# A change to a kernel

A Trainium2 kernel in raw Bass. Each change is traced through the code before it is run; then its result is given, and at the end why.

## The inputs

From the reference program:

~~~python
D_MODEL = 1024
BATCH = 1
SEQ = 512
DEPTH = 1
DEC_BATCH = 8
DEC_SEQ = 1
PAST_LEN = 4096
PAGE_SIZE = 128
D_MIX = D_MODEL
D_REC = D_MIX // 2
D_CONV = D_MIX - D_REC
REC_HEADS = 8
REC_HEAD_DIM = D_REC // REC_HEADS
REC_CONV_W = 4
RG_C = 8.0
CONF_CONV_W = 31
N_MEM = 256
XA_HEADS = 4
XA_HEAD_DIM = D_MODEL // XA_HEADS
N_EXPERTS = 64
TOP_K = 8
N_GROUPS = 8
TOPK_GROUPS = 4
D_EXPERT = D_MODEL // 4
D_SHARED = D_EXPERT
ROUTED_SCALE = 2.5
EXPERT_BLOCK = 128
LN_EPS = 1e-5
ALPHA = (2 * DEPTH) ** 0.25
BETA = (8 * DEPTH) ** -0.25
kernel_name = 'hymba_griffin_conformer_moe_decoder_step'
~~~

The reference program's inputs, by name, type and shape:

~~~text
x_prompt: float32 [1, 512, 1024]
x_sample: float32 [8, 1, 1024]
mem_prompt: float32 [1, 256, 1024]
state_rglru_h: float32 [1, 8, 512]
state_rglru_conv: float32 [1, 8, 3, 512]
state_dwconv: float32 [1, 8, 30, 512]
cache_mem_k: float32 [1, 8, 256, 4, 256]
cache_mem_v: float32 [1, 8, 256, 4, 256]
w_in: float32 [1, 1024, 2048]
b_in: float32 [1, 2048]
w_conv_a: float32 [1, 4, 512]
b_conv_a: float32 [1, 512]
w_rg_a: float32 [1, 8, 64, 64]
b_rg_a: float32 [1, 512]
w_rg_x: float32 [1, 8, 64, 64]
b_rg_x: float32 [1, 512]
rg_lambda: float32 [1, 512]
w_conv_b: float32 [1, 31, 512]
b_conv_b: float32 [1, 512]
ln_c_g: float32 [1, 512]
ln_c_b: float32 [1, 512]
w_out: float32 [1, 1024, 1024]
ln1_g: float32 [1, 1024]
ln1_b: float32 [1, 1024]
w_q: float32 [1, 1024, 1024]
w_k: float32 [1, 1024, 1024]
w_v: float32 [1, 1024, 1024]
w_o: float32 [1, 1024, 1024]
ln2_g: float32 [1, 1024]
ln2_b: float32 [1, 1024]
w_router: float32 [1, 1024, 64]
router_bias: float32 [1, 64]
w1_e: float32 [1, 64, 1024, 256]
w3_e: float32 [1, 64, 1024, 256]
w2_e: float32 [1, 64, 256, 1024]
w1_s: float32 [1, 1024, 256]
w3_s: float32 [1, 1024, 256]
w2_s: float32 [1, 256, 1024]
ln3_g: float32 [1, 1024]
ln3_b: float32 [1, 1024]
~~~

## The kernel

This version passes the check below. Parts that the changes do not touch are left out, as marked.

~~~python
from contextlib import ExitStack
import math
import concourse.bass as bass
from concourse import mybir
ALU = mybir.AluOpType
ACT = mybir.ActivationFunctionType
AX = mybir.AxisListType
F32 = mybir.dt.float32
I32 = mybir.dt.int32
U32 = mybir.dt.uint32
BF16 = mybir.dt.bfloat16
P = 128
D = 1024
KC = D // P
SEQ, NS = 512, 8
T = SEQ + NS
HALF = T // 2
RC = 4
TT = 5
N_MEM, XH, XD = 256, 4, 256
E, FE, TOPK = 64, 256, 8
WA, WB = 4, 31
# ... lines 23 to 27 left out
NROW = T * TOPK
FAR = 8192.0
LCAP = 64
ROUNDS = (T + CAP - LCAP + CAP - 1) // CAP
# ... lines 32 to 34 left out
PAR_SPEC = [("b_in", 16), ("w_conv_a", 16), ("b_conv_a", 4), ("b_rg_a", 4), ("b_rg_x", 4), ("rg_lambda", 4),
            ("b_conv_b", 4), ("ln_c_g", 4), ("ln_c_b", 4), ("ln1_g", 8), ("ln1_b", 8), ("ln2_g", 8), ("ln2_b", 8)]
PAR_AT = {}
_row = 0
for _n, _k in PAR_SPEC:
# ... lines 40 to 46 stand in the diff
GROUPS += [(f"ra{c}", "A") for c in range(RC)] + [(f"ri{c}", "A") for c in range(RC)]
GROUPS += [("k0", "A"), ("cmean", "V"), ("k1", "A"), ("cvar", "A"), ("kt0", "A"), ("kt1", "A"), ("hlast", "V")]
GROUPS += [(f"wo{c}", "V") for c in range(KC)] + [("mean1", "V"), ("v1a", "A"), ("var1", "A"), ("v1b", "A")]
GROUPS += [(f"q{c}", "A") for c in range(KC)] + [("qs", "A")]
ATTENTION = ["sc0", "sc1", "sc2", "pt0", "sc3", "pt1", "pt2", "pt3", "o0", "o1", "o2", "o3", "o4", "o5", "o6", "o7",
             "xa0", "xa1", "ssT", "xa2", "spT", "xa3"]
GROUPS += [(name, "V" if name[0] == "x" else "A") for name in ATTENTION]
GROUPS += [(f"xa{c}", "V") for c in range(4, KC)]
GROUPS += [("mean2a", "V"), ("var2a", "A"), ("os", "A"), ("osT", "A")]
GROUPS += [(f"xb{c}", "V") for c in range(KC)]
GROUPS += [("h1a0", "A"), ("mean2b", "V"), ("h3a0", "V"), ("var2b", "A"), ("h1b0", "A"), ("rt0", "A"),
           ("rt1", "A"), ("x20", "A"), ("rtT", "A"), ("x21", "A"), ("x22", "A")]
GROUPS += [("h3b0", "V"), ("h1a1", "A"), ("h3a1", "V"), ("h1b1", "A"), ("key", "V"), ("h3b1", "V"), ("beaten", "V"),
           ("swT", "A"), ("x23", "A"), ("sorted", "V"), ("order", "V"), ("x24", "A"), ("rank", "V"), ("count", "V")]
GROUPS += [(f"so{t}", "V") for t in range(TT)]
# ... lines 62 to 72 stand in the diff
def is_light(n):
    return n % NB in LIGHT
def lights(k):
    return len(LIGHT) * (k // NB) + sum(1 for l in LIGHT if l <= k % NB)
# ... lines 77 to 82 left out
def width(t):
    return P if t < TT - 1 else NS
def decoder_step(nc: bass.Bass, ins, outs):
    I = ins
    (o_yp, o_ys, o_hp, o_cap, o_cbp, o_mk, o_mv, o_hs, o_cas, o_cbs) = outs
    with ExitStack() as ctx:
        def sb(name, shape, dt=F32):
            return ctx.enter_context(nc.sbuf_tensor(name, shape, dt))
        def sem(name):
            return ctx.enter_context(nc.semaphore(name))
        x2_rows = nc.dram_tensor("x2_rows", [T, D], F32)
        q_rows = nc.dram_tensor("q_rows", [NS, D], F32)
        y_rows = nc.dram_tensor("y_rows", [NROW, D], F32)
        arena = sb("arena", [P, 3 * 8192])
        act_mem = sb("act_mem", [P, A_SIZE])
        kv_mem = sb("kv_mem", [P, 4096])
        mk_mem = sb("mk_mem", [P, 2048])
        ident = sb("ident", [P, P])
# ... lines 101 to 103 left out
        par = sb("par", [P, NPAR])
# ... lines 105 to 111 left out
        small = sb("small", [P, 44])
        order = sb("order", [1, E], I32)
        psum = ctx.enter_context(nc.psum_tensor("psum", [P, 4, D], F32))
# ... lines 115 to 120 left out
        xT = rows(A0, KC)
# ... lines 122 to 125 left out
        x_tok = act_mem[:, A3:A3 + TT * D].rearrange("p (t n) -> p t n", t=TT)
        raw_par = act_mem[0:P, A1:A1 + P]
        raw_wcb = act_mem[0:P, A1 + P:A1 + 2 * P]
# ... lines 129 to 152 left out
        sp = mk_mem[0:32, 1344:1600]
# ... lines 154 to 157 left out
        base = act_mem[:, A1:A1 + TT * D].rearrange("p (t n) -> p t n", t=TT)
# ... lines 159 to 180 left out
        idx_y = sb("idx_y", [P, NB], U32)
        idx_x = sb("idx_x", [P, NB], U32)
        over = sb("over", [P, 1], I32)
        ln3g, ln3b = kv_mem[:, 0:1024], kv_mem[:, 1024:2048]
        R = [kv_mem[:, 2048 + 320 * n:2368 + 320 * n].rearrange("p (t e) -> p t e", t=TT) for n in range(6)]
        score_t = kv_mem[0:E, 0:T]
# ... lines 187 to 203 left out
        slots_r = gate_w[:, 0, 2, 0:CAP]
        slots2 = gate_w[:, 0, 3, :]
        sw = kv_mem[:, 3328:3968].rearrange("p (t n) -> p t n", t=TT)
        wr = gate_w[:, 1, :, :].rearrange("p c n -> p (c n)").rearrange("p (k e) -> p k e", k=KC)
# ... lines 208 to 214 stand in the diff
            return wcb[:, c:(WB - 1) * RC:RC].unsqueeze(1).broadcast_to([P, NS, WB - 1])
        def value_cache(b):
            return cache(0, b) if b < 4 else cache(2, b - 4)
        def wslot(n):
            return arena[:, 8192 * n:8192 * n + 8192].rearrange("p (k n) -> p k n", k=KC)
        def cache(n, b):
            return arena[:, 8192 * n + 2048 * b:8192 * n + 2048 * b + 2048].rearrange("p (m n) -> p m n", m=2)
        def ew(n):
            at = 6144 * n
            return (arena[:, at:at + 4096].rearrange("p (w k n) -> p w k n", w=2, k=KC),
                    arena[:, at + 4096:at + 6144].rearrange("p (k n) -> p k n", k=2))
        q_all = arena[:, 0:NS * D].rearrange("p (b n) -> p b n", b=NS)
        w1s = arena[:, 16384:18432].rearrange("p (k n) -> p k n", k=KC)
        w3s = arena[:, 18432:20480].rearrange("p (k n) -> p k n", k=KC)
        w2s = arena[:, 20480:22528].rearrange("p (k n) -> p k n", k=2)
        s_full = sem("s_full")
        s_emA = sem("s_emA")
        s_emV = sem("s_emV")
        s_par = sem("s_par")
# ... lines 234 to 244 stand in the diff
        s_stateout = sem("s_stateout")
        s_kout = sem("s_kout")
        s_const = sem("s_const")
        s_gwz = sem("s_gwz")
        s_late = sem("s_late")
        s_v = sem("s_v")
# ... lines 251 to 278 left out
        s_val = [sem(f"s_val{n}") for n in range(NS // 2)]
# ... lines 280 to 287 left out
        s_sw = sem("s_sw")
        s_perm = sem("s_perm")
        s_selp = sem("s_selp")
# ... lines 291 to 297 stand in the diff
        m_ip = sem("m_ip")
        m_idx = sem("m_idx")
        m_iv = sem("m_iv")
# ... lines 301 to 311 left out
        m_yv = sem("m_yv")
        m_s = [sem(f"m_s{n}") for n in range(2)]
        m_z = sem("m_z")
# ... lines 315 to 322 stand in the diff
        s_sd = sem("s_sd")
        s_var = sem("s_var")
        s_res = sem("s_res")
        def emptied(eng, g):
            who = GROUPS[g][1]
            n = sum(1 for _, w in GROUPS[:g + 1] if w == who)
            eng.wait_ge(s_emA if who == "A" else s_emV, n)
        def wait_out(eng, name):
            emptied(eng, GID[name])
# ... lines 332 to 338 stand in the diff
            for name, k in spec:
                a = I[name][0]
                src = a.rearrange("j (c p) -> (j c) p", p=P) if name == "w_conv_a" else a.rearrange("(c p) -> c p", p=P)
                eng.dma_start(raw_par[PAR_AT[name]:PAR_AT[name] + k, :], src).then_inc(s, 16)
        block = ctx.enter_context(nc.Block())
# ... lines 344 to 354 stand in the diff
                sp.dma_start(wslot(slot), src.rearrange("(k p) n -> p k n", p=P)).then_inc(s_load[n], 16)
            def big_cache(n, slot, src, b0):
                for b in range(4):
                    sp.dma_start(cache(slot, b), src[0, b0 + b].rearrange("(p m) h d -> p m (h d)", m=2)).then_inc(
                        s_load[n], 16)
            big(2, 2, I["w_v"][0])
            wait_out(sp, "cb")
            sp.dma_start(mem_tok, I["mem_prompt"][0].rearrange("(m p) n -> p m n", p=P)).then_inc(s_mem, 16)
            wait_full(sp, "zs3")
            big(3, 0, I["w_k"][0])
            wait_full(sp, "zg3")
            big(4, 1, I["w_out"][0])
# ... lines 367 to 369 left out
            sp.dma_start(wr, I["w_router"][0].rearrange("(k p) e -> p k e", p=P)).then_inc(s_wr, 16)
# ... lines 371 to 376 left out
            big(5, 0, I["w_q"][0])
# ... lines 378 to 393 left out
            for b in range(NS):
                sp.dma_start(q_all[:, b, :], q_rows[b:b + 1, :].broadcast_to([P, D])).then_inc(s_qall[b // 2], 16)
            def values(b):
                sp.dma_start(value_cache(b), I["cache_mem_v"][0, b].rearrange("(p m) h d -> p m (h d)", m=2)).then_inc(
# ... lines 398 to 402 left out
            for n in range(4):
                sp.dma_start(wslot(1)[:, :, 256 * n:256 * n + 256], w_o[:, :, 256 * n:256 * n + 256]).then_inc(s_wo[n], 16)
# ... lines 405 to 407 left out
            sp.wait_ge(s_ss, NS)
# ... lines 409 to 411 left out
            sp.dma_start(w1s, I["w1_s"][0].rearrange("(k p) n -> p k n", p=P)).then_inc(s_load[8], 16)
            sp.dma_start(w3s, I["w3_s"][0].rearrange("(k p) n -> p k n", p=P)).then_inc(s_load[8], 16)
            sp.dma_start(w2s, I["w2_s"][0].rearrange("(k p) n -> p k n", p=P)).then_inc(s_load[8], 16)
            def expert(n, e, s):
                wu, wd = ew(n)
                sp.dma_start(wu[:, 0], I["w1_e"][0, e].rearrange("(p k) n -> p k n", k=KC)).then_inc(s, 16)
                sp.dma_start(wu[:, 1], I["w3_e"][0, e].rearrange("(p k) n -> p k n", k=KC)).then_inc(s, 16)
                sp.dma_start(wd, I["w2_e"][0, e].rearrange("(k p) n -> p k n", p=P)).then_inc(s, 16)
# ... lines 420 to 423 left out
            sp.dma_start(ln3g, I["ln3_g"][0].rearrange("(a n) -> a n", a=1).broadcast_to([P, D])).then_inc(s_lnw, 16)
            sp.dma_start(ln3b, I["ln3_b"][0].rearrange("(a n) -> a n", a=1).broadcast_to([P, D])).then_inc(s_lnw, 16)
# ... lines 426 to 438 left out
            n_max = sp.value_load(over[0:1, 0:1], min_val=0, max_val=T + CAP)
# ... lines 440 to 443 left out
            for p in range(2):
                sp.wait_ge(m_s[p], 16 * (E // 2))
            sp.wait_ge(s_done, 1)
# ... lines 447 to 457 stand in the diff
            sp.wait_ge(s_stateout, 16 * 2)
            sp.wait_ge(s_kout, 16 * 2)
        @block.gpsimd
        def _(gp):
            load_parameters(gp, PAR_SPEC[8:], s_par2)
            gp.memset(ident[:, :], 0.0).then_inc(s_const, 1)
            gp.dma_start(st_h, I["state_rglru_h"][0]).then_inc(s_state, 16)
            gp.dma_start(st_ca, I["state_rglru_conv"][0].rearrange("b j n -> (b j) n")).then_inc(s_state, 16)
            for r in range(2):
                gp.dma_start(st_cb[:, r, :], I["state_dwconv"][0, 4 * r:4 * r + 4].rearrange("b j n -> (b j) n")).then_inc(s_state, 16)
            gp.wait_ge(s_const, 1)
            gp.affine_select(out=ident[:, :], in_=ident[:, :], compare_op=ALU.not_equal, fill=1.0, base=0,
                             pattern=[[-1, P]], channel_multiplier=1).then_inc(s_const, 1)
            gp.memset(mean_d[:, :], 1.0 / D).then_inc(s_const, 1)
# ... lines 472 to 477 stand in the diff
                for q in range(2):
                    gp.dma_start(gate_w[64 * q:64 * q + 64, m, :, 64 * q:64 * q + 64],
                                 I[name][0].rearrange("(c q) i j -> q i c j", q=2)[q]).then_inc(s_gw, 16)
            gp.dma_start(o_cas[0, :, 0:WA - 2, :], I["state_rglru_conv"][0, :, 1:WA - 1, :]).then_inc(s_stateout, 16)
            gp.dma_start(o_cbs[0, :, 0:WB - 2, :], I["state_dwconv"][0, :, 1:WB - 1, :]).then_inc(s_stateout, 16)
            wait_out(gp, "cb")
            for c in range(RC):
                gp.tensor_tensor(cprod_b[:, c], cbT[:, c, :].rearrange("p (b j) -> p b j", b=NS), wb_row(c),
                                 ALU.mult).then_inc(s_convp, 1)
            gp.wait_ge(s_glu, RC)
            for c in range(RC):
                gp.tensor_scalar(cT[:, c, SEQ:T], gluT[:, c, SEQ:T], wb_tap(c, WB - 1), col("b_conv_b", c),
# ... lines 490 to 492 left out
            gp.iota(slots, pattern=[[1, CAP]], base=0, channel_multiplier=0, allow_small_or_imprecise_dtypes=True).then_inc(s_late, 1)
            gp.wait_ge(s_late, 2)
            gp.affine_select(out=tri, in_=tri, compare_op=ALU.is_gt, fill=0.0, base=0, pattern=[[1, P]],
                             channel_multiplier=-1).then_inc(s_late, 1)
# ... lines 497 to 501 left out
            gp.iota(row8, pattern=[[0, TT]], base=0, channel_multiplier=TOPK,
                    allow_small_or_imprecise_dtypes=True).then_inc(s_late, 1)
            gp.iota(tile8, pattern=[[TOPK * P, TT]], base=-int(FAR), channel_multiplier=0,
                    allow_small_or_imprecise_dtypes=True).then_inc(s_late, 1)
            gp.wait_ge(s_late, 7)
            gp.affine_select(out=rmask[:, 4:5], in_=rmask[:, 4:5], compare_op=ALU.is_gt, fill=0.0, base=NS,
                             pattern=[[0, 1]], channel_multiplier=-1).then_inc(s_late, 1)
            gp.affine_select(out=tri8, in_=tri8, compare_op=ALU.is_gt, fill=0.0, base=0, pattern=[[1, 8], [-1, 8]],
                             channel_multiplier=0).then_inc(s_late, 1)
            gp.dma_start(rbias, I["router_bias"][0].rearrange("(a n) -> a n", a=1).broadcast_to([P, E])).then_inc(s_rt, 16)
# ... lines 512 to 597 left out
            n_max = gp.value_load(over[0:1, 0:1], min_val=0, max_val=T + CAP)
            with gp.If(n_max > CAP):
# ... lines 600 to 603 left out
                with gp.Fori(1, E * (ROUNDS - 1) + 1) as i:
# ... lines 605 to 608 left out
                    gp.wait_ge(f_sem["ya"], i)
                    gp.wait_ge(f_sem["yv"], i)
                    gp.sem_inc(m_go, 1)
                    scatter(0, 0, f_sem["s"])
# ... lines 613 to 626 stand in the diff
                g = GID[name]
                if g >= 4:
                    emptied(pe, g - 4)
                return bank(name)
            def mm(out, lhsT, rhs, first, last):
                return pe.matmul(out, lhsT, rhs, start=first, stop=last)
            def wide(name, w, act, ks, before=None):
                ps = open_group(name)
                for n, k in enumerate(ks):
                    if before is not None:
                        before(k)
                    for h in range(2):
                        last = mm(ps[:, 512 * h:512 * h + HALF], w(k), act(k)[:, HALF * h:HALF * h + HALF],
                                  n == 0, n == len(ks) - 1)
                last.then_inc(s_full, 1)
# ... lines 642 to 665 stand in the diff
                for c in range(RC):
                    turn(ps[:, NS * c:NS * c + NS], st_h[:, c * P:(c + 1) * P], NS)
                for c in range(RC):
                    last = turn(ps[:, 32 + 24 * c:32 + 24 * c + 24], st_ca[:, c * P:(c + 1) * P], 24)
                last.then_inc(s_full, 1)
                ps = open_group("cb")
                for c in range(RC):
                    for r in range(2):
# ... lines 674 to 685 stand in the diff
                at = (j + RC) % (2 * RC)
                wide(name, lambda k: wslot(1)[:, k, at * P:(at + 1) * P], lambda k: xT[:, k, :], range(KC))
            pe.wait_ge(s_mem, 16)
            for g in range(2):
                ps = open_group(f"mt{g}")
                for c in range(4):
                    for m in range(2):
                        last = turn(ps[:, 256 * c + P * m:256 * c + P * m + P], mem_tok[:, m, (4 * g + c) * P:(4 * g + c + 1) * P])
                last.then_inc(s_full, 1)
            def memory(names, w, s, first=0):
                pe.wait_ge(s, 16)
                for m, name in enumerate(names, first):
                    ps = open_group(name)
                    for k in range(KC):
                        for n in range(2):
                            last = mm(ps[:, 512 * n:512 * n + 512], memT[:, k, m * P:(m + 1) * P],
                                      w[:, k, 512 * n:512 * n + 512], k == 0, k == KC - 1)
                    last.then_inc(s_full, 1)
            wait_out(pe, "mt1")
            memory(("v0",), wslot(2), s_load[2])
            wait_out(pe, "zu3")
            pe.wait_ge(s_glu, RC)
            ps = open_group("tails")
            for c in range(RC):
                turn(ps[0:38, c * P:(c + 1) * P], uT[:, c, T - 38:T])
            for c in range(RC):
                last = turn(ps[0:38, 512 + c * P:512 + (c + 1) * P], gluT[:, c, T - 38:T])
            last.then_inc(s_full, 1)
# ... lines 714 to 721 left out
            def norm_var(name, w, sqs, n):
                wide(name, lambda k: w[:, :], lambda k: sqs[:, k, :], range(n),
                     before=lambda k: pe.wait_ge(s_sq, norm_at[0] + k + 1))
# ... lines 725 to 732 left out
            for g in range(2):
# ... lines 734 to 737 left out
                last.then_inc(s_full, 1)
# ... lines 739 to 742 left out
            last.then_inc(s_full, 1)
# ... lines 744 to 753 left out
            def value_half(name, n):
# ... lines 755 to 758 left out
                last.then_inc(s_full, 1)
# ... lines 760 to 765 left out
            for j in range(KC):
                wide(f"q{j}", lambda k: wslot(0)[:, k, j * P:(j + 1) * P], lambda k: xT[:, k, :], range(KC),
                     before=(lambda k: pe.wait_ge(s_ln, RC + k + 1)) if j == 0 else None)
# ... lines 769 to 772 left out
            last.then_inc(s_full, 1)
            def scores(t):
# ... lines 775 to 779 left out
                last.then_inc(s_full, 1)
            def turn_probs(t):
# ... lines 782 to 787 left out
                last.then_inc(s_full, 1)
            def prompt_out(j):
# ... lines 790 to 794 left out
                last.then_inc(s_full, 1)
            def turn_sample_scores():
                ps = open_group("ssT")
                pe.wait_ge(s_ss, NS)
                for m in range(2):
                    last = turn(ps[0:32, m * P:(m + 1) * P], ss[:, m, :])
                last.then_inc(s_full, 1)
            def turn_sample_probs():
# ... lines 803 to 806 left out
                last.then_inc(s_full, 1)
            def half_wide(name, w, act, ks, h, before=None):
# ... lines 809 to 813 left out
                last.then_inc(s_full, 1)
# ... lines 815 to 837 left out
            def half_var(name, h):
                half_wide(name, lambda k: mean_d[:, :], lambda k: sq[:, k, :], range(KC), h,
                          before=lambda k: pe.wait_ge(s_sq, norm_at[0] + k + 1))
# ... lines 841 to 853 left out
            last.then_inc(s_full, 1)
# ... lines 855 to 859 left out
            last.then_inc(s_full, 1)
# ... lines 861 to 874 left out
            def router(name, h, before=None):
# ... lines 876 to 880 left out
                last.then_inc(s_full, 1)
            def turn_x(t):
# ... lines 883 to 886 left out
                last.then_inc(s_full, 1)
            router("rt0", 0)
            router("rt1", 1, before=lambda k: pe.wait_ge(s_ln, RC + 2 * KC + k + 1))
# ... lines 890 to 895 left out
            last.then_inc(s_full, 1)
# ... lines 897 to 910 left out
            mm(ps[0:E, 512:513], key_bias, ones[0:1, 0:1], False, True).then_inc(s_full, 1)
# ... lines 912 to 914 left out
            mm(ps[:, 0:1], beats.rearrange("p h e -> p (h e)"), ones[0:E, 0:1], True, True).then_inc(s_full, 1)
# ... lines 916 to 920 left out
            last.then_inc(s_full, 1)
# ... lines 922 to 928 left out
            last.then_inc(s_full, 1)
            ps = open_group("order")
            mm(ps[0:1, 0:E], expert_no, perm_b, True, True).then_inc(s_full, 1)
# ... lines 932 to 937 left out
            last.then_inc(s_full, 1)
# ... lines 939 to 941 left out
            last.then_inc(s_full, 1)
            wait_out(pe, "h1b1")
            wait_out(pe, "h3b1")
            def shared_out(t):
# ... lines 946 to 957 left out
                last.then_inc(s_full, 1)
# ... lines 959 to 1070 left out
            n_max = pe.value_load(over[0:1, 0:1], min_val=0, max_val=T + CAP)
            with pe.If(n_max > CAP):
                pe.wait_ge(m_ya, E)
                pe.wait_ge(m_yv, heavies(E - 1))
                with pe.Fori(0, E * (ROUNDS - 1)) as i:
# ... lines 1076 to 1079 left out
                    pe.wait_ge(f_sem["xc"], i + 1)
                    pe.wait_ge(f_sem["w"], 48 * i + 48)
                    up(0, 0).then_inc(f_sem["h"], 1)
                    pe.wait_ge(f_sem["hd"], i + 1)
# ... lines 1084 to 1101 stand in the diff
            load_parameters(act, PAR_SPEC[:8], s_par)
            act.dma_start(raw_wcb[0:WB * RC, :], I["w_conv_b"][0].rearrange("j (c p) -> (j c) p", p=P)).then_inc(s_wcbl, 16)
# ... lines 1104 to 1112 stand in the diff
            act.activation(c8[:, 1, :], c8[:, 0, :], ACT.Exp, scale=-1.0).then_inc(s_c8e, 1)
            for c in range(RC):
                empty(f"zv{c}", halves(gluT[:, c, :]), ACT.Identity, bias=col("b_in", 8 + c))
            for c in range(RC):
# ... lines 1117 to 1124 left out
            for g in range(2):
                wait_full(act, f"mt{g}")
                act.activation(memT[:, 4 * g:4 * g + 4, :], bank(f"mt{g}").rearrange("p (c m) -> p c m", c=4), ACT.Copy).then_inc(s_emA, 1)
            wait_full(act, "v0")
            act.activation(v_tok[:, 0, :], bank("v0"), ACT.Copy).then_inc(s_emA, 1)
            wait_full(act, "tails")
            act.activation(tail[:, :, :], bank("tails")[0:38, :].rearrange("p (m n) -> p m n", m=2), ACT.Copy).then_inc(s_emA, 1)
# ... lines 1132 to 1145 left out
            act.activation(k_tok[:, 0, :], bank("k0"), ACT.Copy).then_inc(s_emA, 1)
# ... lines 1147 to 1160 left out
            act.activation(k_tok[:, 1, :], bank("k1"), ACT.Copy).then_inc(s_emA, 1)
# ... lines 1162 to 1166 left out
            act.activation(memT_late, memT[:, :, P:2 * P], ACT.Copy).then_inc(s_memc, 1)
            act.wait_ge(s_memc, 1)
            for g in range(2):
                wait_full(act, f"kt{g}")
                act.activation(keyT[:, 4 * g:4 * g + 4, :], bank(f"kt{g}").rearrange("p (c m) -> p c m", c=4), ACT.Copy).then_inc(s_emA, 1)
# ... lines 1172 to 1175 left out
            act.activation(v_tok[:, 1, 0:512], bank("v1a")[:, 0:512], ACT.Copy).then_inc(s_emA, 1)
# ... lines 1177 to 1179 left out
            act.activation(v_tok[:, 1, 512:1024], bank("v1b")[:, 0:512], ACT.Copy).then_inc(s_emA, 1)
# ... lines 1181 to 1184 left out
            act.activation(q_s, bank("qs")[0:NS, :], ACT.Copy).then_inc(s_emA, 1)
            def softmax_exp(t):
# ... lines 1187 to 1196 left out
                last.then_inc(s_emA, 1)
            def take_probs(t):
                wait_full(act, f"pt{t}")
                act.activation(prT[:, :, t * P:(t + 1) * P], bank(f"pt{t}").rearrange("p (k n) -> p k n", k=KC), ACT.Copy).then_inc(s_emA, 1)
            def take_out(j):
                wait_full(act, f"o{j}")
                act.activation(oT[:, j, 0:SEQ], bank(f"o{j}")[:, 0:SEQ], ACT.Copy).then_inc(s_emA, 1)
            for name in ATTENTION:
                if name == "ssT":
                    act.wait_ge(s_smax, 5)
                    act.activation(sp, bank("ssT")[0:32, 0:N_MEM], ACT.Exp, bias=small[0:32, 25:26], scale=XD ** -0.5,
                                   accum_out=small[0:32, 26:27]).then_inc(s_emA, 1)
                elif name == "spT":
                    act.wait_ge(s_weigh, 1)
                    wait_full(act, "spT")
                    act.activation(weigh_diag, bank("spT")[:, 0:64].rearrange("p (m b h) -> p m h b", m=2, h=XH),
                                   ACT.Copy).then_inc(s_emA, 1)
# ... lines 1214 to 1221 left out
            def half_squares(h):
                for k in range(KC):
                    act.wait_ge(s_sub, norm_at[0] + k + 1)
                    act.activation(half(sq[:, k, :], h), half(xT[:, k, :], h), ACT.Square).then_inc(s_sq, 1)
            def half_root(name, h):
                wait_full(act, name)
                act.activation(half(rstd[:, :], h), bank(name)[:, 0:HALF], ACT.Sqrt, bias=eps_t[:, 0:1]).then_inc(s_emA, 1)
# ... lines 1229 to 1234 left out
            def shared_silu(name, h):
                wait_full(act, name)
                act.activation(half(sh1[:, "ab".index(name[2]), :], h), bank(name)[:, 0:HALF], ACT.Silu).then_inc(s_emA, 1)
# ... lines 1238 to 1244 left out
            last.then_inc(s_emA, 1)
            wait_full(act, "osT")
            act.activation(oT[:, :, SEQ:T], bank("osT")[:, 0:64].rearrange("p (j b) -> p j b", j=KC), ACT.Copy).then_inc(s_emA, 1)
# ... lines 1248 to 1253 left out
            for h in range(2):
                wait_full(act, f"rt{h}")
                act.activation(score_t[:, HALF * h:HALF * h + HALF], bank(f"rt{h}")[0:E, 0:HALF], ACT.Sigmoid).then_inc(s_emA, 1)
            def take_x(t):
                w = width(t)
                wait_full(act, f"x2{t}")
                act.activation(base[0:w, t, :], bank(f"x2{t}")[0:w, :], ACT.Copy).then_inc(s_emA, 1)
                emptied(act, GID[f"x2{t}"])
                act.dma_start(x2_rows[t * P:t * P + w, :], base[0:w, t, :]).then_inc(s_x2out, 16)
# ... lines 1263 to 1265 left out
            act.activation(R[0][:, 0:4, :], bank("rtT")[:, 0:4 * E].rearrange("p (t e) -> p t e", t=4), ACT.Copy).then_inc(s_ssum, 1)
            act.activation(R[0][0:NS, 4, :], bank("rtT")[0:NS, 4 * E:5 * E], ACT.Copy).then_inc(s_emA, 1)
# ... lines 1268 to 1272 left out
            act.activation(swT, bank("swT")[:, 0:T], ACT.Copy).then_inc(s_emA, 1)
# ... lines 1274 to 1293 left out
            def h_step(n, n_light):
                act.wait_ge(m_ht, n_light)
                act.activation(hidT[:, n % 2, 0:P], psum[:, 2, 512 * (n % 2) + 256:512 * (n % 2) + 256 + P],
                               ACT.Copy).then_inc(m_hc, 1)
# ... lines 1298 to 1328 left out
            n_max = act.value_load(over[0:1, 0:1], min_val=0, max_val=T + CAP)
# ... lines 1330 to 1338 left out
            for n, t in enumerate(LAST_ORDER):
                w = width(t)
                act.wait_ge(s_var, n + 1)
                act.activation(small[0:w, 36:37], small[0:w, 35:36], ACT.Sqrt, bias=eps_t[0:w, 0:1]).then_inc(s_sd, 1)
                dst = o_yp[0, t * P:(t + 1) * P, :] if t < 4 else o_ys[:, 0, :]
                act.wait_ge(s_res, n + 1)
                act.dma_start(dst, base[0:w, t, :]).then_inc(s_final, 16)
        @block.vector
        def _(dve):
            count = [0]
            def chain(ins):
                count[0] += 1
                ins.then_inc(s_v, 1)
# ... lines 1352 to 1360 stand in the diff
            wait_full(dve, "st")
            link(dve.tensor_copy(h0t[:, :, :], bank("st")[:, 0:32].rearrange("p (c b) -> p c b", c=RC)))
            dve.tensor_copy(caT, bank("st")[:, 32:128].rearrange("p (c b) -> p c b", c=RC)).then_inc(s_emV, 1)
            wait_full(dve, "cb")
            chain(dve.tensor_copy(cbT[:, 0:2, :], bank("cb")[:, 0:480].rearrange("p (c b) -> p c b", c=2)))
            dve.tensor_copy(cbT[:, 2:4, :], bank("cb")[:, 512:992].rearrange("p (c b) -> p c b", c=2)).then_inc(s_emV, 1)
            lam = par[:, PAR_AT["rg_lambda"]:PAR_AT["rg_lambda"] + RC]
# ... lines 1368 to 1385 left out
            def conv_sample(x, state, out, taps, wtap, wrow, bias, c):
                link(dve.tensor_scalar(out[:, c, SEQ:T], x[:, c, SEQ:T], wtap(taps - 1), bias, ALU.mult, ALU.add))
# ... lines 1388 to 1415 left out
            dve.tensor_tensor(cT[:, :, SEQ:T], cT[:, :, SEQ:T], csum_b, ALU.add).then_inc(s_convs, 1)
# ... lines 1417 to 1444 left out
            def norm_mean(mean, x, n):
                wait_full(dve, mean)
                for k in range(n):
                    ins = dve.tensor_tensor(halves(x[:, k, :]), halves(x[:, k, :]), two(bank(mean)), ALU.subtract)
                    if k < n - 1:
                        ins.then_inc(s_sub, 1)
                    else:
                        ins.then_inc(s_emV, 1)
# ... lines 1453 to 1466 left out
            for c in range(RC):
                dve.wait_ge(s_v, done[c])
                dve.tensor_tensor(h[c][:, SEQ:T], h[c][:, SEQ:T], b[c][:, SEQ:T], ALU.add).then_inc(s_h, 1)
# ... lines 1470 to 1476 left out
            dve.tensor_copy(tail[0:9, 0, :], bank("hlast")[0:9, 0:512]).then_inc(s_emV, 1)
            def residual(name, k):
                wait_full(dve, name)
                dve.scalar_tensor_tensor(halves(xT[:, k, :]), halves(xT[:, k, :]), ALPHA, two(bank(name)),
                                         ALU.mult, ALU.add).then_inc(s_emV, 1)
                wait_out(dve, name)
                if k > 0:
                    first = xT[:, 0, :] if k == 1 else xsum[:, 0, :]
                    ins = dve.tensor_tensor(xsum[:, 0, :], first, xT[:, k, :], ALU.add)
                    if k < KC - 1:
                        link(ins)
                    else:
                        ins.then_inc(s_xsum, 1)
# ... lines 1490 to 1493 left out
            def softmax_max(t):
# ... lines 1495 to 1497 left out
                dve.tensor_scalar(small[:, o + 4:o + 8], small[:, o:o + 4], -XD ** -0.5, None, ALU.mult).then_inc(s_smax, 1)
            def softmax_scale(t):
# ... lines 1500 to 1506 left out
                for h in range(XH):
                    pr = probs[:, t % 2, h, :]
                    ins = dve.tensor_scalar(pr, pr, small[:, 27 + h:28 + h], None, ALU.mult)
                    if h < XH - 1:
                        chain(ins)
                ins.then_inc(s_prob, 1)
            def sample_scores(b):
# ... lines 1514 to 1518 left out
                for m in range(2):
                    for h in range(XH):
                        ins = dve.tensor_tensor_reduce(junk, kc[:, m, XD * h:XD * h + XD], q_all[:, b, XD * h:XD * h + XD],
# ... lines 1522 to 1524 left out
                ins.then_inc(s_ss, 1)
# ... lines 1526 to 1538 left out
            def half_residual(name, h):
# ... lines 1540 to 1542 left out
                dve.scalar_tensor_tensor(x, x, ALPHA, bank(name)[:, 0:HALF], ALU.mult, ALU.add).then_inc(s_emV, 1)
                wait_out(dve, name)
                if k > 0:
                    total = half(xsum[:, 0, :], h)
                    ins = dve.tensor_tensor(total, half(xT[:, 0, :], h) if k == 1 else total, x, ALU.add)
                    if k < KC - 1:
                        link(ins)
                    else:
                        ins.then_inc(s_xsum, 1)
            def half_center(name, h):
                wait_full(dve, name)
                for k in range(KC):
                    x = half(xT[:, k, :], h)
                    ins = dve.tensor_tensor(x, x, bank(name)[:, 0:HALF], ALU.subtract)
                    if k < KC - 1:
                        ins.then_inc(s_sub, 1)
                    else:
                        ins.then_inc(s_emV, 1)
# ... lines 1561 to 1568 left out
            def gated(name, h):
# ... lines 1570 to 1572 left out
                dve.tensor_tensor(half(shT[:, j, :], h), half(sh1[:, j, :], h), bank(name)[:, 0:HALF], ALU.mult).then_inc(s_emV, 1)
# ... lines 1574 to 1577 left out
            dve.tensor_scalar(small[0:32, 25:26], small[0:32, 24:25], -XD ** -0.5, None, ALU.mult).then_inc(s_smax, 1)
            wait_out(dve, "ssT")
            link(dve.reciprocal(small[0:32, 31:32], small[0:32, 26:27]))
            dve.tensor_scalar(sp, sp, small[0:32, 31:32], None, ALU.mult).then_inc(s_prob, 1)
# ... lines 1582 to 1642 left out
            dve.sem_inc(s_emV, 1)
# ... lines 1644 to 1648 left out
            dve.tensor_copy(rank_col, bank("beaten")[:, 0:1]).then_inc(s_emV, 1)
# ... lines 1650 to 1661 left out
            sorted_part(share_p, E).then_inc(s_emV, 1)
            wait_out(dve, "sorted")
            wait_full(dve, "order")
            dve.tensor_copy(order[:, :], bank("order")[0:1, 0:E]).then_inc(s_emV, 1)
# ... lines 1666 to 1678 left out
            dve.tensor_scalar(place[:, :, 0:E], place[:, :, 0:E], 1.0, None, ALU.subtract).then_inc(s_emV, 1)
            wait_full(dve, "count")
            link(dve.tensor_tensor(mk_mem[:, 520:584], bank("count")[:, 0:E], bump, ALU.add))
            dve.tensor_reduce(cmax, mk_mem[:, 520:584], AX.X, ALU.max).then_inc(s_emV, 1)
# ... lines 1683 to 1686 left out
            def shared_sum(t):
# ... lines 1688 to 1691 left out
                dve.scalar_tensor_tensor(base[0:w, t, :], base[0:w, t, :], ALPHA, bank(f"so{t}")[0:w, :],
                                         ALU.mult, ALU.add).then_inc(s_emV, 1)
# ... lines 1694 to 1777 left out
            n_max = dve.value_load(over[0:1, 0:1], min_val=0, max_val=T + CAP)
            with dve.If(n_max > CAP):
# ... lines 1780 to 1785 left out
                dve.scalar_tensor_tensor(spill, place[:, :, 0:E], float(LCAP), bump.unsqueeze(1).broadcast_to([P, TT, E]),
                                         ALU.is_ge, ALU.mult).then_inc(f_sem["fix"], 1)
# ... lines 1788 to 1799 left out
                    dve.wait_ge(f_sem["sl"], i + 1)
                    hd(0).then_inc(f_sem["hd"], 1)
                    dve.wait_ge(f_sem["y"], i + 1)
                    yh(0, 0).then_inc(f_sem["yv"], 1)
# ... lines 1804 to 1831 stand in the diff
        'w_conv_b', 'b_conv_b', 'ln_c_g', 'ln_c_b', 'w_out', 'ln1_g', 'ln1_b', 'w_q', 'w_k', 'w_v', 'w_o', 'ln2_g',
        'ln2_b', 'w_router', 'router_bias', 'w1_e', 'w3_e', 'w2_e', 'w1_s', 'w3_s', 'w2_s', 'ln3_g', 'ln3_b']
_OUTS = [(1, 512, 1024), (8, 1, 1024), (1, 1, 512), (1, 1, 3, 512), (1, 1, 30, 512), (1, 1, 256, 4, 256),
         (1, 1, 256, 4, 256), (1, 8, 512), (1, 8, 3, 512), (1, 8, 30, 512)]
def kernel(**inputs):
# ... lines 1837 to 1841 left out
    arrays, ins = {}, {}
    for name in _INS:
        a = _np.ascontiguousarray(inputs[name])
        arrays[f"in_{name}_dram"] = a
        ins[name] = nc.dram_tensor(f"in_{name}_dram", a.shape, _mybir.dt.from_np(a.dtype), kind="ExternalInput").ap()
    outs = [nc.dram_tensor(f"out_{i}_dram", shape, _mybir.dt.float32, kind="ExternalOutput").ap()
            for i, shape in enumerate(_OUTS)]
    decoder_step(nc, ins, outs)
    r = _run(nc, [arrays], core_ids=[0])
    return tuple(r.results[0][f"out_{i}_dram"] for i in range(len(_OUTS)))
~~~

## The check

Each version is built for the chip and then run in the instruction-level simulator with its race detector on. The run must end, and the outputs must be finite and agree with the reference within bounds. A version can fail by a data race, a semaphore race, a deadlock, NaN or inf, wrong values, a read of memory that it has not written, or a refusal by the build. The simulator fills memory that was never written with NaN and refuses most reads of bytes that still belong to an earlier tile.

## Change 1, to the kernel above

~~~diff
--- before.py
+++ after.py
@@ -40,7 +40,7 @@
     PAR_AT[_n] = _row
     _row += _k
 NPAR = _row
-GROUPS = [(f"x{c}", "AV"[c % 2]) for c in range(KC)] + [("par", "V")]
+GROUPS = [(f"x{t}", "AV"[t % 2]) for t in range(TT)] + [("par", "V")]
 GROUPS += [(f"zv{c}", "A") for c in range(RC)] + [("st", "V"), ("cb", "V")] + [(f"zs{c}", "A") for c in range(RC)]
 GROUPS += [(f"zu{c}", "A") for c in range(RC)] + [(f"zg{c}", "A") for c in range(RC)]
 GROUPS += [("mt0", "A"), ("mt1", "A"), ("v0", "A"), ("tails", "A")]
@@ -62,11 +62,7 @@
 GID = {name: g for g, (name, _) in enumerate(GROUPS)}
 SORT_CONSTS = 11 + NB + len(LIGHT)
 LAST_ORDER = [4, 0, 1, 2, 3]
-PARTS = [(0, 3), (3, 5), (5, 7), (7, 8)]
-POOL_ROWS = (1, 4)
-PE_ROWS = [(2,), (3,), (5,), ()]
-DVE_ROWS = [(0,), (), (6,), (7,)]
-SMALL_ROWS = [(0, 2), (3,), (5, 6), (7,)]
+TOK = P // TOPK
 PAIR = {f"so{t}": (t + 2) % 3 for t in range(TT)}
 A0, A1, A2, A3, A4 = 0, 4160, 8320, 12480, 16640
 A_SIZE = A4 + 2080
@@ -208,7 +204,8 @@
         rounds_t = small[:, 38:38 + ROUNDS - 1]
         far2 = small[:, 43:44]
         st6 = sb("st6", [P, 2, 6])
-        y_in = [arena[:, 8192 * n:8192 * n + 8192].rearrange("p (j n) -> p j n", j=TOPK) for n in range(3)]
+        y_in = [arena[:, 8192 * n:8192 * n + 8192].rearrange("p (s l n) -> p s l n", s=2, l=4) for n in range(3)]
+        sum_rows = sb("sum_rows", [P, 2, 2 * TOK])
         def wb_tap(c, j):
             return wcb[:, j * RC + c:j * RC + c + 1]
         def wb_row(c):
@@ -234,11 +231,11 @@
         s_par2 = sem("s_par2")
         s_wcbl = sem("s_wcbl")
         s_state = sem("s_state")
-        s_x = sem("s_x")
+        s_x = [sem(f"s_x{t}") for t in range(TT)]
         s_gw = sem("s_gw")
         s_mem = sem("s_mem")
         s_load = [sem(f"s_load{n}") for n in range(9)]
-        s_win = [sem(f"s_win{n}") for n in range(4)]
+        s_win = [sem(f"s_win{n}") for n in range(KC)]
         s_wo = [sem(f"s_wo{n}") for n in range(4)]
         s_out = sem("s_out")
         s_tailout = sem("s_tailout")
@@ -291,7 +288,6 @@
         s_order = sem("s_order")
         s_table = sem("s_table")
         s_over = sem("s_over")
-        s_rowv = sem("s_rowv")
         s_abs = sem("s_abs")
         s_w = [sem(f"s_w{n}") for n in range(4)]
         m_oh = sem("m_oh")
@@ -315,8 +311,8 @@
         m_go = sem("m_go")
         f_sem = {n: sem("f_" + n) for n in ("w", "oh", "ip", "iv", "idx", "g", "xt", "xc", "h", "sl", "hd", "y", "ya",
                                             "yv", "s", "it", "fix")}
-        s_yin = [[sem(f"s_yin{q}{n}") for n in range(3)] for q in range(len(PARTS))]
-        s_ypool = sem("s_ypool")
+        s_yin = [[sem(f"s_yin{q}{n}") for n in range(3)] for q in range(2)]
+        s_sumc = sem("s_sumc")
         s_ysum = sem("s_ysum")
         s_final = sem("s_final")
         s_fin = sem("s_fin")
@@ -332,7 +328,7 @@
         def wait_full(eng, name):
             eng.wait_ge(s_full, GID[name] + 1)
         def bank(name):
-            return psum[:, PAIR.get(name, GID[name] % 4), :]
+            return psum[:, PAIR.get(name, (GID[name] + 3) % 4), :]
         def two(ap):
             return ap.rearrange("p (h n) -> p h n", h=2)[:, :, 0:HALF]
         def load_parameters(eng, spec, s):
@@ -344,11 +340,11 @@
         @block.sync
         def _(sp):
             for t in range(4):
-                sp.dma_start(x_tok[:, t, :], I["x_prompt"][0, t * P:(t + 1) * P, :]).then_inc(s_x, 16)
-            sp.dma_start(x_tok[0:NS, 4, :], I["x_sample"][:, 0, :]).then_inc(s_x, 16)
+                sp.dma_start(x_tok[:, t, :], I["x_prompt"][0, t * P:(t + 1) * P, :]).then_inc(s_x[t], 16)
+            sp.dma_start(x_tok[0:NS, 4, :], I["x_sample"][:, 0, :]).then_inc(s_x[4], 16)
             w_in = I["w_in"][0].rearrange("(k p) n -> p k n", p=P)
             for k in range(KC):
-                sp.dma_start(wslot(0)[:, k, :], w_in[:, k, 1024:2048]).then_inc(s_win[k // 2], 16)
+                sp.dma_start(wslot(0)[:, k, :], w_in[:, k, 1024:2048]).then_inc(s_win[k], 16)
             for k in range(KC):
                 sp.dma_start(wslot(1)[:, k, :], w_in[:, k, 0:1024]).then_inc(s_load[1], 16)
             def big(n, slot, src):
@@ -447,11 +443,14 @@
             for n, t in enumerate(LAST_ORDER):
                 w = width(t)
                 if n >= 3:
-                    sp.wait_ge(s_rowv, n - 2)
-                for q, (j0, j1) in enumerate(PARTS):
-                    sp.dma_start(y_in[n % 3][0:w, j0:j1, :],
-                                 y_rows[t * D:t * D + w * TOPK, :].rearrange("(p j) n -> p j n", j=TOPK)[:, j0:j1, :]).then_inc(
-                        s_yin[q][n % 3], 16)
+                    sp.wait_ge(s_ysum, n - 2)
+                y = y_rows[t * D:t * D + w * TOPK, :]
+                if w < P:
+                    sp.dma_start(y_in[n % 3][0:w * TOPK, 0, 0, :], y).then_inc(s_yin[0][n % 3], 16)
+                    continue
+                for s in range(2):
+                    sp.dma_start(y_in[n % 3][:, s], y.rearrange("(l s p) n -> s p l n", l=4, s=2)[s]).then_inc(
+                        s_yin[s][n % 3], 16)
             sp.wait_ge(s_out, 16 * (2 + 2))
             sp.wait_ge(s_final, 16 * TT)
             sp.wait_ge(s_tailout, 16 * 4)
@@ -472,6 +471,13 @@
             gp.memset(mean_c[:, :], 1.0 / 512).then_inc(s_const, 1)
             gp.memset(ones[:, :], 1.0).then_inc(s_const, 1)
             gp.memset(eps_t[:, :], EPS).then_inc(s_const, 1)
+            gp.memset(sum_rows[:, :, :], 1.0).then_inc(s_sumc, 1)
+            gp.wait_ge(s_sumc, 1)
+            gp.affine_select(out=sum_rows[:, :, :], in_=sum_rows[:, :, :], compare_op=ALU.is_ge, fill=0.0, base=0,
+                             pattern=[[P, 2], [-TOPK, 2 * TOK]], channel_multiplier=1).then_inc(s_sumc, 1)
+            gp.wait_ge(s_sumc, 2)
+            gp.affine_select(out=sum_rows[:, :, :], in_=sum_rows[:, :, :], compare_op=ALU.is_ge, fill=0.0, base=TOPK - 1,
+                             pattern=[[-P, 2], [TOPK, 2 * TOK]], channel_multiplier=-1).then_inc(s_sumc, 1)
             gp.memset(gate_w[:, :, :, :], 0.0).then_inc(s_gwz, 1)
             gp.wait_ge(s_gwz, 1)
             for m, name in enumerate(("w_rg_a", "w_rg_x")):
@@ -613,14 +619,6 @@
                     gp.wait_ge(f_sem["s"], 16 * i)
                     gp.sem_inc(f_sem["it"], 1)
             gp.sem_inc(s_done, 1)
-            for n, t in enumerate(LAST_ORDER):
-                w = width(t)
-                rows_in = y_in[n % 3][0:w]
-                gp.wait_ge(s_yin[0][n % 3], 16 * (n // 3 + 1))
-                gp.tensor_tensor(rows_in[:, 0, :], rows_in[:, 0, :], rows_in[:, POOL_ROWS[0], :], ALU.add).then_inc(s_ypool, 1)
-                gp.wait_ge(s_ypool, 2 * n + 1)
-                gp.wait_ge(s_yin[1][n % 3], 16 * (n // 3 + 1))
-                gp.tensor_tensor(rows_in[:, 0, :], rows_in[:, 0, :], rows_in[:, POOL_ROWS[1], :], ALU.add).then_inc(s_ypool, 1)
         @block.tensor
         def _(pe):
             def open_group(name):
@@ -642,24 +640,36 @@
             def turn(out, in_, n=P):
                 return pe.transpose(out, in_, ident[0:n, 0:n])
             pe.wait_ge(s_const, 2)
-            pe.wait_ge(s_x, 16 * TT)
-            for c in range(KC):
-                ps = open_group(f"x{c}")
-                for t in range(TT):
-                    w = width(t)
-                    last = turn(ps[:, t * P:t * P + w], x_tok[0:w, t, c * P:(c + 1) * P], w)
+            for t in range(TT):
+                pe.wait_ge(s_x[t], 16)
+                w = width(t)
+                ps = open_group(f"x{t}")
+                for c in range(KC):
+                    last = turn(ps[:, w * c:w * c + w], x_tok[0:w, t, c * P:(c + 1) * P], w)
                 last.then_inc(s_full, 1)
-            pe.wait_ge(s_const, 6)
-            pe.wait_ge(s_par, 16 * 8)
-            pe.wait_ge(s_par2, 16 * (len(PAR_SPEC) - 8))
-            pe.wait_ge(s_wcbl, 16)
-            ps = open_group("par")
-            turn(ps[:, 0:NPAR], raw_par[0:NPAR, :], NPAR)
-            turn(ps[:, 512:512 + WB * RC], raw_wcb[0:WB * RC, :], WB * RC).then_inc(s_full, 1)
-            def first_weights(k):
-                wait_out(pe, f"x{k}")
-                if k % 2 == 0:
-                    pe.wait_ge(s_win[k // 2], 16 * 2)
+            def turn_parameters():
+                pe.wait_ge(s_const, 6)
+                pe.wait_ge(s_par, 16 * 8)
+                pe.wait_ge(s_par2, 16 * (len(PAR_SPEC) - 8))
+                pe.wait_ge(s_wcbl, 16)
+                ps = open_group("par")
+                turn(ps[:, 0:NPAR], raw_par[0:NPAR, :], NPAR)
+                turn(ps[:, 512:512 + WB * RC], raw_wcb[0:WB * RC, :], WB * RC).then_inc(s_full, 1)
+            first = 3
+            for c in range(first):
+                open_group(f"zv{c}")
+            wait_out(pe, "x3")
+            wait_out(pe, "x4")
+            for k in range(KC):
+                pe.wait_ge(s_win[k], 16)
+                for c in range(first):
+                    for h in range(2):
+                        last = mm(bank(f"zv{c}")[:, 512 * h:512 * h + HALF], wslot(0)[:, k, c * P:(c + 1) * P],
+                                  xT[:, k, HALF * h:HALF * h + HALF], k == 0, k == KC - 1)
+                    if k == KC - 1:
+                        last.then_inc(s_full, 1)
+                if k == KC - 2:
+                    turn_parameters()
             def turn_states():
                 pe.wait_ge(s_state, 16 * 4)
                 ps = open_group("st")
@@ -674,12 +684,11 @@
                         at = 512 * (c // 2) + 240 * (c % 2) + 120 * r
                         last = turn(ps[:, at:at + 120], st_cb[:, r, c * P:(c + 1) * P], 120)
                 last.then_inc(s_full, 1)
-            for j in range(2 * RC):
+            for j in range(first, 2 * RC):
                 if j == RC:
                     turn_states()
                 name = ("zv", "zs")[j // RC] + str(j % RC)
-                wide(name, lambda k: wslot(0)[:, k, j * P:(j + 1) * P], lambda k: xT[:, k, :], range(KC),
-                     before=first_weights if j == 0 else None)
+                wide(name, lambda k: wslot(0)[:, k, j * P:(j + 1) * P], lambda k: xT[:, k, :], range(KC))
             pe.wait_ge(s_load[1], 16 * KC)
             for j in range(2 * RC):
                 name = ("zu", "zg")[j // RC] + str(j % RC)
@@ -1084,18 +1093,24 @@
                     down(0, 0).then_inc(f_sem["y"], 1)
             pe.wait_ge(m_ya, E)
             pe.wait_ge(m_yv, heavies(E - 1))
+            pe.wait_ge(s_sumc, 3)
             for n, t in enumerate(LAST_ORDER):
                 w = width(t)
-                if w < P:
-                    continue
+                lanes = 4 if w == P else 1
                 if n >= 4:
-                    pe.wait_ge(s_rowv, n - 3)
-                for q in range(3):
-                    pe.wait_ge(s_yin[q][n % 3], 16 * (n // 3 + 1))
-                    for j in PE_ROWS[q]:
-                        for h in range(2):
-                            last = mm(psum[0:w, n % 4, 512 * h:512 * h + 512], ident[0:w, 0:w],
-                                      y_in[n % 3][0:w, j, 512 * h:512 * h + 512], j == 2, j == 5)
+                    pe.wait_ge(s_res, n - 3)
+                ps = psum[:, n % 4, :]
+                for h in range(2):
+                    for l in range(lanes):
+                        mm(ps[32 * l:32 * l + 32, 512 * h:512 * h + 512], ident[0:w, 32 * l:32 * l + 32],
+                           base[0:w, t, 512 * h:512 * h + 512], True, False)
+                for s in range(2 if w == P else 1):
+                    pe.wait_ge(s_yin[s][n % 3], 16 * (n // 3 + (0 if n % 3 == 0 and n > 0 and s == 1 else 1)))
+                    k = min(P, w * TOPK)
+                    for h in range(2):
+                        for l in range(lanes):
+                            last = mm(ps[32 * l:32 * l + 32, 512 * h:512 * h + 512], sum_rows[0:k, s, :],
+                                      y_in[n % 3][0:k, s, l, 512 * h:512 * h + 512], False, s == 1 or w < P)
                 last.then_inc(s_ysum, 1)
         @block.scalar
         def _(act):
@@ -1104,9 +1119,11 @@
             def empty(name, out, func=ACT.Copy, **kw):
                 wait_full(act, name)
                 act.activation(out, two(bank(name)), func, **kw).then_inc(s_emA, 1)
-            for c in range(0, KC, 2):
-                wait_full(act, f"x{c}")
-                act.activation(xT[:, c, :], bank(f"x{c}")[:, 0:T], ACT.Copy).then_inc(s_emA, 1)
+            for t in range(0, TT, 2):
+                w = width(t)
+                wait_full(act, f"x{t}")
+                act.activation(xT[:, :, t * P:t * P + w], bank(f"x{t}")[:, 0:KC * w].rearrange("p (c t) -> p c t", c=KC),
+                               ACT.Copy).then_inc(s_emA, 1)
             wait_out(act, "par")
             act.activation(c8[:, 0, :], par[:, PAR_AT["rg_lambda"]:PAR_AT["rg_lambda"] + RC], ACT.Abs).then_inc(s_abs, 1)
             act.wait_ge(s_abs, 1)
@@ -1352,9 +1369,9 @@
                 return count[0]
             def link(ins):
                 dve.wait_ge(s_v, chain(ins))
-            for c in range(1, KC, 2):
-                wait_full(dve, f"x{c}")
-                dve.tensor_copy(xT[:, c, :], bank(f"x{c}")[:, 0:T]).then_inc(s_emV, 1)
+            for t in range(1, TT, 2):
+                wait_full(dve, f"x{t}")
+                dve.tensor_copy(xT[:, :, t * P:t * P + P], bank(f"x{t}").rearrange("p (c t) -> p c t", c=KC)).then_inc(s_emV, 1)
             wait_full(dve, "par")
             link(dve.tensor_copy(par[:, :], bank("par")[:, 0:NPAR]))
             dve.tensor_copy(wcb[:, :], bank("par")[:, 512:512 + WB * RC]).then_inc(s_emV, 1)
@@ -1804,28 +1821,15 @@
             dve.wait_ge(s_lnw, 32)
             for m, t in enumerate(LAST_ORDER):
                 w = width(t)
-                x = base[0:w, t, :]
-                for q in range(len(PARTS)):
-                    if q == 3 and w == P:
-                        dve.wait_ge(s_ysum, m)
-                        link(dve.tensor_tensor(x, x, psum[0:w, m % 4, :], ALU.add))
-                    if q == 0:
-                        dve.wait_ge(s_ypool, 2 * (m + 1))
-                    else:
-                        dve.wait_ge(s_yin[q][m % 3], 16 * (m // 3 + 1))
-                    for j in (DVE_ROWS if w == P else SMALL_ROWS)[q]:
-                        ins = dve.tensor_tensor(x, x, y_in[m % 3][0:w, j, :], ALU.add)
-                        if j < TOPK - 1:
-                            link(ins)
-                ins.then_inc(s_rowv, 1)
-                dve.wait_ge(s_rowv, m + 1)
+                x, total = base[0:w, t, :], psum[0:w, m % 4, :]
+                dve.wait_ge(s_ysum, m + 1)
                 for n in range(2):
-                    link(dve.bn_stats(st6[0:w, n, :], base[0:w, t, 512 * n:512 * n + 512]))
+                    link(dve.bn_stats(st6[0:w, n, :], total[:, 512 * n:512 * n + 512]))
                 dve.bn_aggr(small[0:w, 34:36], st6[0:w, :, :]).then_inc(s_var, 1)
                 dve.wait_ge(s_var, m + 1)
                 dve.wait_ge(s_sd, m + 1)
                 link(dve.reciprocal(small[0:w, 37:38], small[0:w, 36:37]))
-                link(dve.scalar_tensor_tensor(x, x, small[0:w, 34:35], ln3g[0:w, :], ALU.subtract, ALU.mult))
+                link(dve.scalar_tensor_tensor(x, total, small[0:w, 34:35], ln3g[0:w, :], ALU.subtract, ALU.mult))
                 dve.scalar_tensor_tensor(x, x, small[0:w, 37:38], ln3b[0:w, :], ALU.mult, ALU.add).then_inc(s_res, 1)
 _INS = ['x_prompt', 'x_sample', 'mem_prompt', 'state_rglru_h', 'state_rglru_conv', 'state_dwconv', 'cache_mem_k',
         'cache_mem_v', 'w_in', 'b_in', 'w_conv_a', 'b_conv_a', 'w_rg_a', 'b_rg_a', 'w_rg_x', 'b_rg_x', 'rg_lambda',
~~~

### Trace

**1. The hunks in order.**
- GROUPS: eight x groups become five, x0..x4, alternating A and V.
- PARTS and the row tables go; `TOK = 16`.
- `y_in` becomes [P, 2, 4, 1024]; `sum_rows` [P, 2, 32] is new.
- `s_x` becomes five semaphores and `s_win` eight. `s_rowv` and `s_ypool` go, `s_sumc` comes, and `s_yin` becomes 2×3.
- `bank` uses `(GID + 3) % 4`.
- SP: per-tile x loads, per-row-block weight loads, and two loads per y tile (one for t=4).
- Pool: builds `sum_rows`; its row adds are removed.
- PE: transposes by token tile, three interleaved zv groups with par inside them, and a final sum of base plus y in PSUM.
- ACT/DVE: empty x by tile. The final DVE loop reads the sum from PSUM.

**2. Do the PSUM banks stay the same for later groups?** Old indices had eight x groups, so par was 8 and zv0 was 9. Now par is 5 and zv0 is 6. Every later index falls by 3, and `(GID[name] + 3) % 4` restores the old bank. The `g - 4` rule in `open_group` still names the previous user of the bank. The x groups take x0→3, x1→0, x2→1, x3→2, x4→3; then par→0, zv0→1, zv1→2, zv2→3, zv3→0. x4 waits for x0 to be emptied.

**3. x transposes.** For t=0, w=128: eight outputs at 128c fill 1024 columns, four in each 2 KiB bank. For t=4, w=8: columns 0:64. ACT copies `[:, 0:KC * w]` as [P,8,8] into xT columns 512:520; for t=0 and 2 it copies [P,8,128]. DVE takes t=1 and 3. The owners match `"AV"[t % 2]`. `s_x[t]` gets exactly one load of 16, and PE waits 16 on each.

**4. Is xT complete before zv0?** `wait_out(pe, "x3")` means s_emV ≥ 2 (x1, x3). `wait_out(pe, "x4")` means s_emA ≥ 3 (x0, x2, x4). All five are covered, which replaces the per-k waits of `first_weights`.

**5. Order of `s_full` with interleaved groups.** x0..x4 bring it to 5. At k=6 all zv matmuls of that k are issued, then `turn_parameters` raises it to 6, which is par's GID+1. At k=7 zv0, zv1 and zv2 raise it to 7, 8 and 9. The order equals the group order.

Bank safety: `open_group("zv0")`, zv1 and zv2 wait for x2, x3 and x4; par waits for x1. The six zv half-banks and par's bank pair 0 are disjoint, so the `first_mm` clears do not touch one another. zv3 goes through `wide`, which waits for par to be emptied.

**6. Could par in the middle deadlock?** ACT empties zv0 only after `wait_out(act, "par")`. DVE copies par once s_full is 6, and PE reaches that without needing any zv group emptied. The parameter loads are issued at the head of the ACT and Pool streams. `s_const` 6 is reached before the `sum_rows` work. No cycle appears.

**7. Weights.** `s_win[k]` gets 16 from one load, and PE waits for every k before its matmul. Later zv3 and zs read blocks already awaited.

**8. `sum_rows` values.** After both selects, 128s + p − 8i ≥ 0 and 7 − 128s − 8i·(−1) − p ≥ 0 hold, so a one remains where i = (128s + p)//8. That is 32 columns: s=0 gives tokens 0..15 and s=1 gives 16..31. Pool waits s_sumc 1 and 2 between its own steps, and PE waits 3.

**9. y layout.** Row = 256l + 128s + p, so token = 32l + (128s + p)/8. Output partitions 32l..32l+31 match. For t=4 there are 64 rows in `[0:64, 0, 0, :]`, k=64, one lane; tokens 0..7 are summed and outputs 8..31 are zero. Unwritten y_in bytes are not read.

**10. `s_yin` values.** n=0 (t=4) increments only s=0, slot 0, to 16; PE waits 16. n=1 and 2: 16 on both. n=3: s=0 waits 32; for s=1 the expression gives 16·(1+0)=16, right because n=0 skipped it. n=4: 32 on both. SP reloads slot 0 after s_ysum ≥ 1 and slot 1 after ≥ 2, so no two loads in flight share a semaphore with a pending wait.

**11. Accumulation flags.** For each h and lane, the identity matmul starts in its own bank × quadrant; the Trainium skill's PSUM page limits `first_mm` to the bank containing the output and the quadrants written. Thus lane 1's start leaves lane 0's bits alone. Each tile's adds follow with start False, and column starts 0/32/64/96 are legal. `ident[:, 32l:32l+32]` selects base rows 32l.., and for t=4 K=8 gives zeros beyond row 7. The output is 512 fp32, one bank.

**12. Are the banks free when the identity matmuls start?** They now precede the `s_yin` wait, and bank pair 0 is used at n=0, where the old code skipped n=0. The normal path is closed by `pe.wait_ge(m_ya, E)` and `m_yv` at `heavies(E - 1)`, the expert output evacuations.

In the overflow branch the last `f_sem["ya"]`/`["yv"]` is not visibly awaited by PE after its `down(0, 0)`. There the new start could overwrite a bank still being read. Previously the s_yin wait, which comes after s_done, stood in the way. Lines 1076–1079 sit at the loop head and could not cover its last trip. This matters only if `n_max > CAP`; mean load is 520·8/64 = 65 rows per expert, and CAP's value is left out. It remains a data-dependent hazard.

**13. Is base final when PE reads it?** DVE writes base in `shared_sum` with s_emV, ahead of its expert work as printed. The Vector queue is strict FIFO, so m_yv from later DVE instructions follows; any PE waits on the so groups are in unprinted lines. DVE's overwrite of base comes after s_ysum m+1, which closes the reverse hazard.

**14. Final DVE loop.** bn_stats reads 512 columns of one bank; scalar_tensor_tensor has one PSUM tensor (total) and one SBUF tensor (ln3g), which is legal. PE's next tile is in another bank pair; at n=4 it returns to pair 0 after `s_res` ≥ 1, given after DVE's last read of m=0. The waits that left with s_ypool and s_rowv guarded row adds that no longer exist.

**15. Space.** `sum_rows` adds 256 bytes per partition. The semaphore net is +4 +4 −1 −6 = +1. Neither total can be formed from the printed lines.

**16. Weighing.** The only live suspicion is the overflow tail in step 12, which needs `n_max > CAP`. The riskiest new access on the ordinary path is the early identity matmul into bank pair 0, closed by the `m_ya`/`m_yv` waits. The forecast is a pass, with a data race as the most likely alternative.

Verdict before the run: it passes the check (chance of passing: 77 in 100).

### Result

The version passed the check.

## Why change 1 passed

A near version failed with a data race:

~~~text
PsumBankConflict: PSUM bank conflict (core 0): DVE READ(psum) and the earlier PE WRITE(psum) both use PSUM bank 4, partitions 0-31, and nothing orders them: the earlier instruction is PE instruction #1210 and engine DVE is only synchronized with PE instructions through #1207.
Prior Instruction I-2212 :  PE Matmult out=[dt.float32@psum_set+2048:[[4096, 128], [1, 512]]] in=[dt.float32@arena_set+21504:[[24576, 128], [1, 512]], dt.float32@act_mem_set+14040:[[18720, 128], [1, 128]]] start_tensor_calc=False stop_tensor_calc=True tile_size=(128, 128) tile_position=(0, 0) 
[cut]
~~~

From that version to this one:

~~~diff
--- before.py
+++ after.py
@@ -329,5 +329,5 @@
             eng.wait_ge(s_full, GID[name] + 1)
         def bank(name):
-            return psum[:, PAIR.get(name, GID[name] % 4), :]
+            return psum[:, PAIR.get(name, (GID[name] + 3) % 4), :]
         def two(ap):
             return ap.rearrange("p (h n) -> p h n", h=2)[:, :, 0:HALF]
~~~

The easiest place to break was the meeting of rotated and fixed PSUM pairs. `GROUPS` loses three x groups, so every index from `par` on falls by 3, while `PAIR` pins `so0` to pair 2 whatever its index. `(GID[name] + 3) % 4` returns every later group to its old pair.

Counted from the printed lists, `order`, `x24`, `rank`, `count`, `so0` have indices 123 to 127. With the +3, `order` uses pair 2, `x24` 3, `rank` 0, `count` 1. `so0` waits for index 123, `order`, which is the last user of pair 2.

The near version has `GID[name] % 4`: `order` moves to pair 3 and `count` to pair 2. `so0` still waits only for `order`, so it may write pair 2 while DVE reads `bank("count")`.

The message fits. `psum_set+2048` is pair 2, bank 4, and `arena_set+21504` is `w2s[:, 1, 0:512]`, so PE #1210 is a shared-expert output matmul. The DVE read is likely `count`'s, with #1207 likely its last matmul; the message names neither group.

Deciding rule, from the skill page and the message: two engines' accesses to one bank and quadrant must be ordered.

On a chip. No chip run of this version is shown, and a pass in the simulator leaves that open.

The trace in hindsight. The forecast was right. Step 2 decided it: later indices fall by 3 and the +3 "restores the old bank". The `g - 4` rule in `open_group` holds for the groups that `PAIR` does not pin; for those that it pins, g − 4 need not name the previous user. For `so1` (128, pair 0), g − 4 is 124, `x24`, in pair 3, while pair 0 was last used by `rank`, 125. `PAIR` was never traced; the guards of the so groups stand in left-out lines, and the restored map keeps what they protected.

Step 13 leans on DVE's `m_yv` increments, which stand in left-out lines, and step 12 on the left-out pair of `down(0, 0)` and value of CAP. Step 12's overflow doubt stays open, since nothing shown says that branch ran. The result settles the other steps for this input in the simulator.

To carry over. When a change adds or removes entries in a list whose index picks a PSUM bank, recompute the bank of each group just before any group with a fixed bank, and check that its wait covers the last user of that bank.
